# A change to a kernel

A Trainium2 kernel in raw Bass. Each change is traced through the code before it is run; then its result is given, and at the end why.

## The inputs

From the reference program:

~~~python
D_MODEL = 1024
BATCH = 1
SEQ = 512
DEPTH = 1
HEAD_DIM = 64
N_HEADS_A = 8
N_KV_A = 2
N_HEADS_B = 8
N_KV_B = 2
WIDTH_A = N_HEADS_A * HEAD_DIM
WIDTH_B = N_HEADS_B * HEAD_DIM
MIX_WIDTH = WIDTH_A + WIDTH_B
Q_BLOCK = 128
WINDOW = 128
GRID_W = 64
ROPE_THETA = 10000.0
EPS = 1e-6
D_FF = ((8 * D_MODEL + 3 * 256 - 1) // (3 * 256)) * 256
IN_COLS = (N_HEADS_A + 2 * N_KV_A + N_HEADS_B + 2 * N_KV_B) * HEAD_DIM
SPLITS = tuple(int(s) for s in np.cumsum([WIDTH_A, N_KV_A * HEAD_DIM, N_KV_A * HEAD_DIM,
                                           WIDTH_B, N_KV_B * HEAD_DIM])[:])
PLE_DIM = 256
D_POOL = D_MODEL // 2
POOL_WINDOWS = (2, 4, 8, 16)
N_POOL_GROUPS = len(POOL_WINDOWS)
POOL_GROUP_DIM = D_POOL // N_POOL_GROUPS
SB_HEADS = 8
SB_HEAD_DIM = 64
D_SB = SB_HEADS * SB_HEAD_DIM
D_FF_2 = ((8 * D_MODEL // 3 + 255) // 256) * 256
D_IN = D_POOL + 3 * D_SB + 2 * D_MODEL
RMS_EPS = 1e-6
_drawn_inputs = setup_inputs
def setup_inputs(seed=0):
    out = dict(first_inputs(seed))
    for name, value in second_inputs(seed + 1).items():
        if name != "x":
            out[name + "_2"] = value
    return out
def setup_inputs(seed=0):
    import zlib
    import numpy as np
    out = dict(_drawn_inputs(seed))
    spreads = {}
    factors = {'sink_b': 8.0,
     'norm_mix_2': 7.882,
     'pool_scale_2': 8.0,
     'norm_ffn_2': 19.236,
     'norm_ple_2': 64.0,
     'norm_final_2': 7.431,
     'p_2': 3.765,
     'w_ple_gate_2': 5.641,
     'w_ple_proj_2': 3.772}
    for name, (base, spread) in spreads.items():
        noise = np.random.default_rng([zlib.crc32(name.encode()), seed]).standard_normal(out[name].shape)
        drawn = base * np.exp(spread * noise) if base else spread * noise
        out[name] = __import__('jax').numpy.asarray(drawn.astype(out[name].dtype))
    for name, factor in factors.items():
        out[name] = (out[name] * factor).astype(out[name].dtype)
    return out
~~~

## The kernel

This version passes the check below. Parts that the changes do not touch are left out, as marked.

~~~python
D = 1024
S = 512
P = 128
KD = D // P
FF = 2816
KF = FF // P
HD = 64
NH = 8
NB = S // P
EPS = 1e-6
SCALE = HD ** -0.5
POOL_WINDOWS = (2, 4, 8, 16)
PADW = 16
RAW = 2048
NEG = -3.0e38
DOWN_TILES = KF // 2
UNITS_IN1, UNITS_OUT1 = 6, 4
UNITS_FF, UNITS_DOWN = 2 * (KF // 2), 2 * KD
UNITS_IN2, UNITS_BRANCH, UNITS_OUT2 = 16, 2, 4
U_IN1 = 0
U_OUT1 = U_IN1 + UNITS_IN1
U_FF1 = U_OUT1 + UNITS_OUT1
U_DOWN1 = U_FF1 + UNITS_FF
U_IN2 = U_DOWN1 + UNITS_DOWN
U_BRA = U_IN2 + UNITS_IN2
U_BRB = U_BRA + UNITS_BRANCH
# ... lines 27 to 29 left out
U_PLEG = U_DOWN2 + UNITS_DOWN
N_UNITS = U_PLEG + 4
SLOTS = 3
NORM_A_STEP = 44
LN_EXP, SILU, SIGMOID = "natural_log_exp_and_others", "silu_and_others", "sigmoid_and_others"
GAINS = ["norm_mix_pre", "norm_mix_post", "norm_ffn_pre", "norm_ffn_post", "norm_mix_2", "norm_ffn_2",
         "norm_ple_2", "norm_final_2", "group_norm_a", "group_norm_b", "pool_scale_2"]
GAIN_W = [KD] * 8 + [4] * 3
GAIN_AT = {n: sum(GAIN_W[:i]) for i, n in enumerate(GAINS)}
G_QN = sum(GAIN_W)
G_KN = G_QN + 1
G_QROT, G_KROT = G_QN + 2, G_QN + 3
G_SINK = G_QN + 4
G_COLS = G_SINK + NH
C_ID, C_ONE, C_TRI, C_NEG1, C_SMASK = (P * i for i in range(5))
C_INVC = 5 * P
C1_AT = C_INVC + 4 * PADW
C_HONE, C_ROT, C_MASK = C1_AT, C1_AT + P, C1_AT + 2 * P
C_COSA, C_SINA, C_COSB, C_SINB = (C1_AT + 4 * P + S * i for i in range(4))
C_COLS = C_SINB + S
SINK_AT = 3 * P
ORDER1 = [5, 4, 0, 10, 1, 2, 6, 3, 7, 8, 9, 11]
LATE1 = 9
LATE_ROT, LATE_ROPE, LATE_V = {9: 2, 10: 13, 11: 23}, {9: 4, 10: 15}, 25
V1 = [5, 11]
NORMED = [4, 0, 1, 2, 3]
ROPED = [c for c in ORDER1 if c not in V1]
ORDER2 = [*range(8, 12), *range(4, 8), *range(12, 16), *range(0, 4), *range(16, 32)]
STEPS = [(0, 2 * c + n, b, 0, NB) for c in range(NH // 2) for b in range(NB) for n in range(2)] + [
    (1, 2 * c + n, b, max(b - 1, 0), min(b + 2, NB)) for c in range(NH // 2) for b in range(NB) for n in range(2)]
def build(nc, xT, pT, weights, gains, consts, outT):
    import concourse.bass as bass
# ... lines 62 to 64 left out
    ACT = mybir.ActivationFunctionType
    ALU = mybir.AluOpType
    AX = mybir.AxisListType
    ctx = ExitStack()
    with ctx:
        def sb(name, shape, dt=f32, stack=ctx):
            return stack.enter_context(nc.sbuf_tensor(name, shape, dt))
        def sem(name):
            return ctx.enter_context(nc.semaphore(name))
        sb("first_row", [P, 224])
        X = sb("X", [P, KD, S])
# ... lines 76 to 78 left out
        with ExitStack() as attention:
            sb("w_hi_first", [P, 2, RAW], stack=attention)
            PT3 = sb("PT3", [P, NB, S], stack=attention)
        w_hi = [sb(f"w_hi{i}", [P, RAW], f32r) for i in range(SLOTS)]
        with ExitStack() as late_projection:
            sb("PP_front", [P, 4, S], stack=late_projection)
            wl = sb("wl", [P, 4, 2, 2 * P], f32r, late_projection)
        PP = sb("PP", [P, KD, S])
# ... lines 87 to 89 left out
        OB = sb("OB", [P, 4, S])
        ident = sb("ident", [P, P])
        ones = sb("ones", [P, P])
        gain = sb("gain", [P, G_COLS])
        stat = sb("stat", [P, 5, NB])
        sb("row_end", [P, 16])
        with ExitStack() as mixer:
# ... lines 97 to 103 left out
        with ExitStack() as shared:
            diag = sb("diag", [P, NB, P], stack=shared)
        factors_sb = sb("factors_sb", [P, S])
        with ExitStack() as lowpart:
            h_lo = sb("h_lo", [P, KD, S], f32r, lowpart)
        F = sb("F", [P, KD, S])
        with ExitStack() as highpart:
            OT = sb("OT", [P, 8, S], stack=highpart)
        h_hi = sb("h_hi", [P, KD, S], f32r)
        with ExitStack() as st:
# ... lines 114 to 118 left out
            QA = sb("QA", [P, NH // 2, S], stack=st)
            QB = sb("QB", [P, NH // 2, S], stack=st)
            KA = sb("KA", [P, 2, S], stack=st)
            KB = sb("KB", [P, 2, S], stack=st)
            prob = sb("prob", [P, 3, S], stack=st)
            VA = sb("VA", [P, NB, P], stack=st)
            VB = sb("VB", [P, NB, P], stack=st)
# ... lines 126 to 129 left out
            PT = sb("PT", [P, 2, NB, S], stack=st)
            ysq = sb("ysq", [P, 2, S], stack=st)
            rt = sb("rt", [P, 5, S], stack=st)
            ident_r = sb("ident_r", [P, P], f32r, st)
            mask_r = sb("mask_r", [P, 2, P], f32r, st)
            nmax = sb("nmax", [P, 64], stack=st)
            den = sb("den", [P, 64], stack=st)
# ... lines 137 to 140 left out
        with ExitStack() as st:
            with ExitStack() as st2:
                Q2 = sb("Q2", [P, 4, S], stack=st2)
                K2 = sb("K2", [P, 4, S], stack=st2)
                V2 = sb("V2", [P, NB, S], stack=st2)
                with ExitStack() as st3:
                    E2 = sb("E2", [P, 2, 1280], stack=st3)
# ... lines 148 to 158 left out
            GA = sb("GA", [P, KD, S], stack=st)
            GB = sb("GB", [P, KD, S], stack=st)
            UP = sb("UP", [P, 4, S], stack=st)
            inv_count = sb("inv_count", [P, 4 * PADW], stack=st)
            c2 = sb("c2", [P, 4 * P], f32r, st)
        with ExitStack() as st:
            OUT = sb("OUT", [P, KD, S], stack=st)
        ps = ctx.enter_context(nc.psum_tensor("ps", [P, 8, S], f32))
        R_BANK, SS_BANK, STEP_BANK = 4, 5, 6
        EPS_BANK, HSUM_BANK, SIDE_BANK = 3, 6, 7
# ... lines 169 to 205 left out
            def __init__(self, sem, base=0):
                self.sem, self.base = sem, base
            def __call__(self, n):
                return self.sem, self.base + n
        NORM_EVENTS = ("squares",
# ... lines 211 to 221 left out
        class Norm:
            def __init__(self, n, kind, before):
                self.n, self.before = n, before
                self.r_bank, self.ss_bank = R_BANK, SS_BANK
                (self.squares, self.summed, self.total, self.var, self.guess, self.diag, self.factor, self.f32,
                 self.hi, self.lo) = (Count(norm_sems[e], norm_counts[e]) for e in NORM_EVENTS)
                self.sums = n + (kind == "wide")
                n_f32 = {"split": n, "late": 1, "wide": 1, "added": n, "final": 0}[kind]
                self.factor_used = self.f32(n_f32)
                for e in NORM_EVENTS:
                    norm_counts[e] += (n if e == "squares" else self.sums if e == "summed" else
                                       n_f32 if e == "f32" else
                                       (n if kind in ("split", "late", "wide") else 0) if e in ("hi", "lo") else
                                       0 if kind == "wide" and e in ("diag", "factor") else 1)
        norms = []
        for n, kind in ((KD, "late"), (4, "split"), (4, "split"), (KD, "added"), (KD, "wide"), (KD, "added"),
                        (KD, "wide"), (KD, "wide"), (KD, "wide"), (KD, "final")):
            norms.append(Norm(n, kind, norms[-1] if norms else None))
        (n_mix_pre, n_group_a, n_group_b, n_mix_post, n_ffn_pre, n_ffn_post, n_mix2, n_ffn2, n_ple,
         n_final) = norms
        n_group_a.r_bank = n_group_a.ss_bank = n_mix_pre.r_bank = n_mix_pre.ss_bank = SIDE_BANK
        PHASES = [("in1", 12, "A", 3, 1), ("out1", KD, "A", 4, 1), ("plep", 4, "A", 4, 1), ("ff1", 2 * KF, "D", 4, 1),
# ... lines 244 to 246 left out
        PLEG_BANKS = (2, 3, 0, 1, 6, 7, 2, 3)
        GROUP, EVAC, BEFORE, BASE, BANK = {}, {}, {}, {}, {}
        counts, groups, users = {"A": 0, "D": 0}, 0, {}
        for phase, n, engines, banks, parts in PHASES:
            BASE[phase] = (groups, counts["A"], counts["D"])
            for j in range(n):
# ... lines 253 to 256 left out
                EVAC[phase, j] = (e, counts[e])
                bank = j + 2 if phase in ("ff1", "in2") and 4 <= j < 6 else j % banks
                if phase == "in2" and j >= 14:
                    bank = j - 8 if j < 16 else 7 if j % 4 == 1 else 6
                if phase == "pleg":
                    bank = PLEG_BANKS[j]
                BANK[phase, j] = bank
                BEFORE[phase, j] = users.get(bank) if bank < 4 or phase == "in2" and j in (14, 15) else None
                users[bank] = (e, counts[e])
        USED = []
        for phase, n, engines, banks, parts in PHASES:
# ... lines 268 to 275 left out
        block = ctx.enter_context(nc.Block())
        PT_slots = [PT[:, 0, :, :], PT[:, 1, :, :], w_raw[2][:, :].rearrange("p (k s) -> p k s", k=NB), PT3[:, :, :]]
        y_last = [sq[:, 1, :], hf[:, 0, :], hf[:, 1, :], sq[:, 0, :]]
        def y_of(j):
            return PP[:, j, :] if j < KD else y_last[j - KD]
        def rot_bank(j):
            return 4 + j % 2 if j < LATE1 else SIDE_BANK
        def tr_bank(s):
            return 4 + (s + 1) % 2
        def out_bank(c):
            return 6 if c < 7 else 5
        def roped_upto(j):
            return sum(c not in V1 for c in ORDER1[:j + 1])
        HALF = S // 2
        def half_of(i):
            return slice(i * HALF, (i + 1) * HALF)
        GATE_BANKS, SUM_BANKS, FACTOR_BANKS = (3, 6), (5, 7), (4, 0)
        def gcol(name, k):
            c = GAIN_AT[name] + k
            return gain[:, c:c + 1]
        X_PARTS = [(0, 1), (1, 2), (2, 4), (4, 6), (6, 8)]
        STORES = [(0, 0, 4), (0, 4, 8), (1, 0, 3), (1, 3, 5), (1, 5, 7), (1, 7, 8)]
        def store(i, k0, k1):
            return (outT[k0 * P:k1 * P, half_of(i)].rearrange("(k p) s -> p k s", p=P), OUT[:, k0:k1, half_of(i)])
        def landed(u):
            return raw_landed[u % SLOTS], 16 * (u // SLOTS + (u % SLOTS > 0))
        def quarter(t, q):
            return t[:, q * RAW // 4:(q + 1) * RAW // 4]
        def tiles_of(u):
            if U_DOWN1 <= u < U_IN2 or U_DOWN2 <= u < U_PLEG:
                return DOWN_TILES
            return 16
        @block.sync
        def _(sp):
            def load(u):
                slot, width = u % SLOTS, tiles_of(u) * P
                if u >= SLOTS:
                    sp.wait_ge(group_done, USED[u - SLOTS])
                if u == U_OUT1 + 2:
                    sp.wait_ge(av_done, NH)
                sp.dma_start(w_raw[slot][:, 0:width], weights[u, :, 0:width]).then_inc(raw_landed[slot], 16)
            for i, (k0, k1) in enumerate(X_PARTS):
                sp.dma_start(X[:, k0:k1, :], xT[k0 * P:k1 * P, :].rearrange("(k p) s -> p k s", p=P)
                             ).then_inc(x_landed[i], 16)
                if i != 1:
                    q = max(i - 1, 0)
                    sp.dma_start(quarter(w_raw[0], q), quarter(weights[0], q)).then_inc(first_landed[q], 16)
            for u in range(1, U_OUT1 + SLOTS):
# ... lines 324 to 326 left out
            for u in range(U_OUT1 + SLOTS, N_UNITS):
# ... lines 328 to 331 left out
                if u == U_IN2 + SLOTS:
                    sp.wait_ge(*n_mix2.total(1))
                    sp.dma_start(wq_raw[:, :], weights[N_UNITS + 1, :, 0:4 * P]).then_inc(wq_landed, 16)
            for n, (i, k0, k1) in enumerate(STORES):
                if n != len(STORES) - 2:
                    sp.wait_ge(out_ready, KD * i + k1)
                    sp.dma_start(*store(i, k0, k1)).then_inc(out_stored, 16)
            sp.wait_ge(out_stored, 16 * len(STORES))
        @block.gpsimd
        def _(pool):
            def sum_squares(nm):
                if nm.before is not None:
                    pool.wait_ge(*nm.before.total(1))
                nc.gpsimd.memset(sqsum[:, :], 0.0).then_inc(nm.summed.sem, 1)
                for j in range(nm.sums - 1):
                    pool.wait_ge(*nm.squares(j + 1))
                    pool.wait_ge(*nm.summed(j + 1))
                    nc.gpsimd.tensor_tensor(sqsum[:, :], sqsum[:, :], sq[:, j % 2, :], ALU.add
                                            ).then_inc(nm.summed.sem, 1)
            def zero_masked(t):
                for at in (0, 512, 896, 1024):
                    v = t[:, at:at + P]
                    last = nc.gpsimd.affine_select(out=v, in_=v, compare_op=ALU.is_gt, fill=0.0, base=0,
                                                   pattern=[[1, P]], channel_multiplier=-1)
                return last
# ... lines 357 to 366 left out
        def _(pe):
            def mm(out, lhsT, rhs, start=True, stop=True, loose=False):
                return nc.tensor.matmul(out, lhsT, rhs, start=start, stop=stop, skip_group_check=loose)
            def three(bank, slot, t, hi, lo, start, stop):
                whi = (wp_hi if slot is None else w_hi[slot])[:, t * P:(t + 1) * P]
                wlo = (wp_lo if slot is None else w_lo[slot])[:, t * P:(t + 1) * P]
                mm(ps[:, bank, :], whi, hi, start, False)
                mm(ps[:, bank, :], whi, lo, False, False)
                return mm(ps[:, bank, :], wlo, hi, False, stop)
            def wait_bank(phase, j):
                if BEFORE[phase, j]:
                    e, n = BEFORE[phase, j]
                    pe.wait_ge(evac_act if e == "A" else evac_dve, n)
            def group(slot, t0, ks, bank, hi, lo, start=True, stop=True, ready=None, hooks={}):
                for n, k in enumerate(ks):
                    if n in hooks:
                        hooks[n]()
                    if ready is not None:
                        pe.wait_ge(ready[0], ready[1] + k + 1)
                    last = three(bank, slot, t0 + n, hi[:, k, :], lo[:, k, :], start and n == 0,
                                 stop and n == len(ks) - 1)
                last.then_inc(group_done, 1)
            def first_units(phase, u, units, ks, hi, lo, readies, before={}, per=2):
                for n, (k, ready) in enumerate(zip(ks, readies)):
                    if n in before:
                        before[n]()
                    pe.wait_ge(*ready)
                    for j in range(per * units):
                        if n == 0:
                            wait_bank(phase, j)
                        if phase == "in1":
                            pe.wait_ge(first_lo, n // 2 + 1)
                        elif n == 0 and j % per == 0:
                            pe.wait_ge(lo_ready, u + j // per)
                        tile = 2 * n + j if phase == "in1" else j % per * len(ks) + n
                        last = three(BANK[phase, j], (u + j // per) % SLOTS, tile, hi[:, k, :], lo[:, k, :],
                                     n == 0, n == len(ks) - 1)
                        if n == len(ks) - 1:
                            last.then_inc(group_done, 1)
            def parts_of(count):
                return [count(k + 1) for k in KS]
            def unit(phase, u, j0, nchunks, ks, hi, lo, after=None, hooks={}):
                pe.wait_ge(lo_ready, u)
                for c in range(nchunks):
                    wait_bank(phase, j0 + c)
                    group(u % SLOTS, c * len(ks), ks, BANK[phase, j0 + c], hi, lo, hooks=hooks.get(j0 + c, {}))
                    if after:
                        after(j0 + c)
            def total(nm):
                if nm.before is None:
                    pe.wait_ge(c0_landed, 32)
                for src, ready, n in ((sqsum[:, :], nm.summed, nm.n), (sq[:, (nm.n - 1) % 2, :], nm.squares, nm.n)):
                    pe.wait_ge(*ready(n))
                    for b in range(NB):
                        last = mm(ps[:, nm.ss_bank, b:b + 1], src[:, b * P:(b + 1) * P], ones[:, 0:1],
                                  ready is nm.summed and b == 0, True, loose=True)
                last.then_inc(nm.total.sem, 1)
            def wide_total(nm):
                pe.wait_ge(*nm.summed(nm.sums))
                mm(ps[:, nm.ss_bank, :], ones[:, :], sqsum[:, :]).then_inc(nm.total.sem, 1)
            def factor(nm):
                pe.wait_ge(*nm.diag(1))
                if nm.before is not None:
                    pe.wait_ge(*nm.before.factor_used)
                mm(ps[:, nm.r_bank, :], ones[:, :], diag[:, :, :]).then_inc(nm.factor.sem, 1)
            KS = range(KD)
            def free_item(j):
                if j >= 0:
                    if ORDER1[j] in V1:
                        pe.wait_ge(v_ready, V1.index(ORDER1[j]) + 1)
                    else:
                        pe.wait_ge(roped, ROPED.index(ORDER1[j]) + 1)
            def item(j):
# ... lines 440 to 442 left out
                if j < LATE1:
                    free_item(j - 2)
                elif j > LATE1:
                    free_item(j - 1)
                if j == 0:
                    pe.wait_ge(c1_landed, 16)
                pe.wait_ge(evac_act, EVAC["in1", j][1])
                if c in V1:
                    for b in range(NB):
                        last = nc.tensor.transpose(ps[:, rot_bank(j), b * P:(b + 1) * P],
                                                   y_of(j)[:, b * P:(b + 1) * P], ident[:, :])
                    last.then_inc(vtr_done, 1)
                    return
                if c in NORMED:
                    n = NORMED.index(c)
                    if n:
                        pe.wait_ge(hvar_ready, n)
                    pe.wait_ge(ysq_ready, n + 1)
                    mm(ps[:, HSUM_BANK, :], c1[:, C_HONE - C1_AT:C_HONE - C1_AT + P], ysq[:, n % 2, :]
                       ).then_inc(hsum_done, 1)
                mm(ps[:, rot_bank(j), :], c1[:, C_ROT - C1_AT:C_ROT - C1_AT + P], y_of(j)).then_inc(rot_done, 1)
            def eps_row():
                pe.wait_ge(eps_diag, 1)
                mm(ps[:, EPS_BANK, :], ones[:, :], rt[:, 4, :]).then_inc(eps_ready, 1)
            def scores(t):
                if t >= 32:
                    return
                kind, h, b, k0, k1 = STEPS[2 * t]
                c = h // 2
                if t >= 2:
                    pe.wait_ge(exp_done, 2 * t - 2)
                else:
                    pe.wait_ge(evac_act, EVAC["in1", 10 + t][1])
                if kind == 0 and b == 0:
                    pe.wait_ge(roped, roped_upto(ORDER1.index(c)))
                    pe.wait_ge(keys_ready, 1)
                if t == 16:
                    pe.wait_ge(roped, len(ROPED))
                    pe.wait_ge(keys_ready, 2)
                    pe.wait_ge(v_ready, 2)
                q, k = (QA, KA) if kind == 0 else (QB, KB)
                w = (k1 - k0) * P
                at = SINK_AT - w if kind else 0
                if kind:
                    pe.wait_ge(sink_ready, 2 * (t - 16) + 2)
                for n in range(2):
                    r = slice(HD * n, HD * n + HD)
                    last = mm(ps[:, (2 * t + n) % 4, at:at + w], q[r, c, b * P:(b + 1) * P],
                              k[r, (c // 2 + n) % 2, k0 * P:k1 * P], True, kind == 0, loose=True)
                if kind:
                    for n in range(2):
                        bank = (2 * t + n) % 4
                        if b:
                            last = mm(ps[:, bank, at:at + P], ident_r[:, :], mask_r[:, 0, :], False, True, loose=True)
                        if b + 1 < NB:
                            last = mm(ps[:, bank, at + w - P:at + w], ident_r[:, :], mask_r[:, 1, :], False, True,
                                      loose=True)
                last.then_inc(s_done, 1)
            first_units("in1", 0, 1, KS, h_hi, h_lo, parts_of(n_mix_pre.lo))
            def beside(j):
                if j == 2:
                    total(n_mix_pre)
                if j == 3:
                    factor(n_mix_pre)
                for i in (0, 1) if j == 2 else (j - 1,) if j <= LATE1 else ():
                    item(i)
            for u in range(1, UNITS_IN1):
                unit("in1", u, 2 * u, 2, KS, h_hi, h_lo, after=beside, hooks={3: {3: eps_row}, 11: {4: lambda: scores(0)}})
            pe.wait_ge(v_ready, 1)
            def weighted(c, n):
                if n == 0:
                    if c:
                        pe.wait_ge(ot_ready, c)
                    else:
                        pe.wait_ge(hvar_ready, len(NORMED))
                    pe.wait_ge(pt_ready, 8 * (c + 1))
                order = ([(kb, 0, NB) for kb in range(NB)] if 2 * c < NH else
                         [(1, 0, 3), (0, 0, 2), (2, 1, 4), (3, 2, 4)])
                kb, q0, q1 = order[n]
                for g in (2 * c, 2 * c + 1):
                    r, v, kv = HD * (g % 2), (VA if g < NH else VB), (g % NH) // 4
                    part = mm(ps[r:r + HD, out_bank(c), q0 * P:q1 * P], v[:, kb, kv * HD:(kv + 1) * HD],
                              PT_slots[g % 4][:, kb, q0 * P:q1 * P], n == 0, n == len(order) - 1, loose=True)
                if n == len(order) - 1:
                    part.then_inc(av_done, 1)
            pe.wait_ge(masks_ready, 2)
            for s, (kind, h, b, k0, k1) in enumerate(STEPS):
                if s and s % 2 == 0:
                    scores(s // 2 + 1)
                if s >= 10 and s % 2 == 0:
                    weighted((s - 10) // 8, (s - 10) % 8 // 2)
                for j, at in LATE_ROT.items():
                    if s == at:
                        item(j)
                pe.wait_ge(pn_ready, s + 1)
                if s == 0:
                    free_item(LATE1 - 2)
                if s == 1:
                    free_item(LATE1 - 1)
                if s >= 2:
                    pe.wait_ge(pt_ready, s - 1)
                for kb in range(k0, k1):
                    last = nc.tensor.transpose(ps[:, tr_bank(s), (kb - k0) * P:(kb - k0 + 1) * P],
                                               prob[:, s % 3, (kb - k0) * P:(kb - k0 + 1) * P], ident[:, :])
                last.then_inc(tr_done, 1)
                if s == 0:
# ... lines 549 to 556 left out
            def total_group_b():
                pe.wait_ge(ot_ready, 8)
                total(n_group_b)
# ... lines 560 to 564 left out
            def ple_early(j0, j1):
                pe.wait_ge(p_lo_ready, 1)
                pe.wait_ge(wp_lo_ready, 1)
                for j in range(j0, j1):
                    wait_bank("plep", j)
                    group(None, 2 * j, range(2), BANK["plep", j], p_hi, p_lo)
            def ple_late(j):
                pe.wait_ge(wl_lo_ready, 1)
                wait_bank("plel", j)
                for k in range(2):
                    whi, wlo = (wl[:, j, part, k * P:(k + 1) * P] for part in range(2))
                    bank = ps[:, BANK["plel", j], :]
                    mm(bank, whi, p_hi[:, k, :], k == 0, False)
                    mm(bank, whi, p_lo[:, k, :], False, False)
                    last = mm(bank, wlo, p_hi[:, k, :], False, k == 1)
                last.then_inc(group_done, 1)
            def ffn(phase, down, u_ff, u_down, nm, mids0, wide):
# ... lines 582 to 598 left out
            ple_early(2, 4)
            ffn("ff1", "down1", U_FF1, U_DOWN1, n_ffn_pre, 0, True)
            ple_late(0)
            total(n_ffn_post)
# ... lines 603 to 606 left out
            def vee(i):
                pe.wait_ge(evac_dve, EVAC["in2", 8 + i][1])
                if i >= 2:
                    pe.wait_ge(v2_ready, i - 1)
                for b in range(NB):
                    last = nc.tensor.transpose(ps[:, 4 + i % 2, b * P:(b + 1) * P],
                                               hf[:, i % 2, b * P:(b + 1) * P], ident[:, :])
                last.then_inc(v2tr_done, 1)
            first_units("in2", U_IN2, 2, KS, h_hi, h_lo, parts_of(n_mix2.lo), {KD - 1: lambda: wide_total(n_mix2)})
            for u in range(2, 8):
                unit("in2", U_IN2 + u, 2 * u, 2, KS, h_hi, h_lo,
                     after=lambda j: vee(j - 9) if 9 <= j < 13 else None)
            def pool_map(i, bank):
                pe.wait_ge(wq_lo_ready, 1)
                pe.wait_ge(pl_lo_ready, i + 1)
                wt = slice(i * P, (i + 1) * P)
                mm(ps[:, bank, :], wq_hi[:, wt], pl_hi[:, i, :], True, False)
                mm(ps[:, bank, :], wq_hi[:, wt], pl_lo[:, i, :], False, False)
                mm(ps[:, bank, :], wq_lo[:, wt], pl_hi[:, i, :], False, True).then_inc(pool_done, 1)
            ZAT = [0, 512, 1024, 896]
            Z2 = [ps[:, 3 * n:3 * n + 3, :].rearrange("p b s -> p (b s)") for n in range(2)]
            def both_scores(i):
                if i:
                    pe.wait_ge(a_done, 2 * i)
                else:
                    pe.wait_ge(evac_dve, EVAC["in2", 13][1])
                    pe.wait_ge(v2_ready, 4)
                for kb in range(NB):
                    for n in range(2):
                        w, r = S - kb * P, slice(HD * n, HD * n + HD)
                        last = mm(Z2[n][:, ZAT[kb]:ZAT[kb] + w], K2[r, i, kb * P:(kb + 1) * P], Q2[r, i, kb * P:S],
                                  kb < 3, True, loose=True)
                last.then_inc(z_done, 1)
            def gate_chunk(j):
                if j < 18:
                    pe.wait_ge(evac_dve, EVAC["in2", j - 2][1])
                elif j % 4 == 1:
                    pe.wait_ge(ob_ready, (j - 16) // 4)
                else:
                    pe.wait_ge(evac_dve, EVAC["in2", j - (2 if j % 4 == 2 else 1)][1])
                if j % 2 == 0:
                    pe.wait_ge(lo_ready, U_IN2 + j // 2)
                group((U_IN2 + j // 2) % SLOTS, j % 2 * KD, KS, BANK["in2", j], h_hi, h_lo)
            def cumulate(h):
                Z = Z2[h % 2]
                for ready, e in ((sp_hi, E2_hi[:, h % 2, :]), (sp_lo, E2_lo[:, h % 2, :])):
                    pe.wait_ge(ready, h + 1)
                    for kb in range(NB):
                        for later in range(kb, NB):
                            w = S - later * P
                            o = ZAT[kb] + (later - kb) * P
                            last = mm(Z[:, o:o + w], c2[:, 0:P] if later == kb else c2[:, P:2 * P],
                                      e[:, ZAT[later]:ZAT[later] + w], False, True, loose=True)
                for kb in range(NB):
                    last = mm(Z[:, ZAT[kb]:ZAT[kb] + P], c2[:, 3 * P:4 * P], c2[:, 2 * P:3 * P], False, True,
                              loose=True)
                last.then_inc(cum_done, 1)
            def both_outputs(i):
                pe.wait_ge(a_done, 2 * i + 2)
                pe.wait_ge(pool_out, i + 1)
                for kb in range(NB):
                    for n in range(2):
                        w, r, h = S - kb * P, slice(HD * n, HD * n + HD), 2 * i + n
                        last = mm(ps[r, 7, kb * P:S], V2[:, kb, h * HD:(h + 1) * HD],
                                  A2[:, n, ZAT[kb]:ZAT[kb] + w], kb == 0, kb == 3, loose=True)
                last.then_inc(av2_done, 1)
            pe.wait_ge(c2_ready, 2)
# ... lines 674 to 691 left out
            for u in range(1, UNITS_OUT2):
                unit("out2", U_OUT2 + u, 2 * u, 2, KS, m_hi, m_lo)
            ffn("ff2", "down2", U_FF2, U_DOWN2, n_ffn2, KF, False)
            first_units("pleg", U_PLEG, 1, KS, h_hi, h_lo, parts_of(n_ple.lo))
            for u in range(1, 4):
                unit("pleg", U_PLEG + u, 2 * u, 2 if u < 3 else 1, KS, h_hi, h_lo,
                     hooks={2: {3: lambda: wide_total(n_ple)}})
            def final_part(i, src):
                for b in (2 * i, 2 * i + 1):
                    last = mm(ps[:, SUM_BANKS[i], b:b + 1], src[:, b * P:(b + 1) * P], ones[:, 0:1],
                              src is sums and b == 2 * i, True, loose=True)
                return last
            def final_factor(i):
                pe.wait_ge(*n_final.diag(i + 1))
                mm(ps[:, FACTOR_BANKS[i], 0:HALF], ones[:, :], diag[:, 2 * i:2 * i + 2, :]).then_inc(n_final.factor.sem, 1)
            slot = (U_PLEG + 3) % SLOTS
            wait_bank("pleg", 7)
            pe.wait_ge(evac_dve, EVAC["pleg", 4][1])
            for i in range(2):
                bank = ps[:, GATE_BANKS[i], half_of(i)]
                for k in KS:
                    t = slice((KD + k) * P, (KD + k + 1) * P)
                    mm(bank, w_hi[slot][:, t], h_hi[:, k, half_of(i)], k == 0, False)
                    mm(bank, w_hi[slot][:, t], h_lo[:, k, half_of(i)], False, False)
                    last = mm(bank, w_lo[slot][:, t], h_hi[:, k, half_of(i)], False, k == KD - 1)
                last.then_inc(half_done, 1)
            sums, square = sqsum[:, :], sq[:, 1, :]
# ... lines 719 to 727 left out
        def _(act):
            n_self = [0]
            def link(ins):
                n_self[0] += 1
                ins.then_inc(act_self, 1)
                act.wait_ge(act_self, n_self[0])
            def af(out, in_, func, **kw):
                return nc.scalar.activation(out, in_, func, **kw)
            def split(u):
                slot, width = u % SLOTS, tiles_of(u)
                act.wait_ge(*landed(u))
                af(w_hi[slot][:, 0:width * P], w_raw[slot][:, 0:width * P], ACT.Copy).then_inc(hi_ready, 1)
            def square(nm, j, src):
                if j >= 2:
                    act.wait_ge(*nm.summed(j))
                af(sq[:, j % 2, :], src, ACT.Square).then_inc(nm.squares.sem, 1)
            def tables(name):
                nc.scalar.preload_act_table_set(name)
            def guess(nm):
                act.wait_ge(*nm.var(1))
                link(af(stat[:, 1, :], stat[:, 0, :], ACT.Ln))
                af(stat[:, 2, :], stat[:, 1, :], ACT.Exp, scale=-0.5).then_inc(nm.guess.sem, 1)
            def high_one(nm, dst, k, n0):
                act.wait_ge(*nm.f32(k + 1))
                af(dst[:, n0 + k, :], hf[:, k % 2, :], ACT.Copy).then_inc(nm.hi.sem, 1)
            def high(nm, dst, n0=0):
                for k in range(nm.n):
                    high_one(nm, dst, k, n0)
            def late_part(nm, name, k):
                af(h_hi[:, k, :], X[:, k, :], ACT.Copy, scale=gcol(name, k)).then_inc(nm.hi.sem, 1)
                square(nm, k, X[:, k, :])
            def wide_guess(nm):
                act.wait_ge(*nm.var(1))
                link(af(hf[:, 1, :], hf[:, 0, :], ACT.Ln, scale=-2.0))
                af(hf[:, 1, :], hf[:, 1, :], ACT.Exp, scale=-0.5).then_inc(nm.guess.sem, 1)
# ... lines 763 to 783 left out
            def vee_block(j, b):
                c = ORDER1[j]
                v = af((VA if c == 5 else VB)[:, b, :], ps[:, rot_bank(j), b * P:(b + 1) * P], ACT.Copy,
                       scale=stat[:, 3, b:b + 1])
                if b == NB - 1:
                    v.then_inc(v_ready, 1)
            def finish(j):
                c = ORDER1[j]
                if c in V1:
                    act.wait_ge(vtr_done, V1.index(c) + 1)
                    act.wait_ge(*n_mix_pre.diag(1))
                    for b in range(NB):
                        vee_block(j, b)
                elif c in NORMED:
                    act.wait_ge(hvar_ready, NORMED.index(c) + 1)
                    link(af(rt[:, 3, :], rt[:, 2, :], ACT.Ln))
                    af(rt[:, 3, :], rt[:, 3, :], ACT.Exp, scale=-0.5).then_inc(hguess_ready, 1)
            def swap_keys(j):
                c = ORDER1[j]
                if c in (4, 10):
                    k = KA if c == 4 else KB
                    act.wait_ge(roped, ROPED.index(c) + 1)
                    for i in range(2):
                        last = af(k[HD * (1 - i):HD * (2 - i), 1, :], k[HD * i:HD * i + HD, 0, :], ACT.Copy)
                    last.then_inc(keys_ready, 1)
            act.wait_ge(c0_landed, 32)
            act.wait_ge(c1_landed, 16)
            af(ident_r[:, :], ident[:, :], ACT.Copy).then_inc(masks_ready, 1)
            af(mask_r[:, :, :], c1[:, C_MASK - C1_AT:C_MASK - C1_AT + 2 * P].rearrange("p (m c) -> p m c", m=2),
               ACT.Copy).then_inc(masks_ready, 1)
            def evacuate(j):
                c = ORDER1[j]
                act.wait_ge(group_done, GROUP["in1", j])
                if j == LATE1:
                    act.wait_ge(p_lo_ready, 1)
                if c in NORMED:
                    n = NORMED.index(c)
                    if n >= 2:
                        act.wait_ge(hsum_done, n - 1)
                    af(ysq[:, n % 2, :], ps[:, BANK["in1", j], :], ACT.Square).then_inc(ysq_ready, 1)
                af(y_of(j), ps[:, BANK["in1", j], :], ACT.Copy).then_inc(evac_act, 1)
# ... lines 825 to 840 left out
            def copy_pt(s):
                kind, h, b, k0, k1 = STEPS[s]
                c = s // 8
                act.wait_ge(tr_done, s + 1)
                if c >= 2 and s % 8 == 0:
                    act.wait_ge(av_done, c - 1)
                n = k1 - k0
                af(PT_slots[(2 * c + s % 2) % 4][:, k0:k1, b * P:(b + 1) * P],
                   ps[:, tr_bank(s), 0:n * P].rearrange("p (b c) -> p b c", b=n), ACT.Copy).then_inc(pt_ready, 1)
            def copy_out(c):
                act.wait_ge(av_done, c + 1)
                af(OT[:, c, :], ps[:, out_bank(c), :], ACT.Copy).then_inc(ot_ready, 1)
            def square_group(nm, c0, j):
                act.wait_ge(ot_ready, c0 + j + 1)
                square(nm, j, OT[:, c0 + j, :])
            for s, (kind, h, b, k0, k1) in enumerate(STEPS):
                w = (k1 - k0) * P + kind
                act.wait_ge(nmax_ready, s + 1)
                if s >= 3:
                    act.wait_ge(tr_done, s - 2)
                at = SINK_AT + 1 - w if kind else 0
                af(prob[:, s % 3, 0:w], ps[:, s % 4, at:at + w], ACT.Exp, bias=nmax[:, s:s + 1],
                   accum_out=den[:, s:s + 1]).then_inc(exp_done, 1)
                if s >= 2:
# ... lines 865 to 869 left out
                if s == LATE_V:
                    act.wait_ge(vtr_done, 2)
                if LATE_V <= s < LATE_V + NB:
                    vee_block(11, s - LATE_V)
                if NORM_A_STEP <= s < NORM_A_STEP + 4:
# ... lines 875 to 901 left out
            def ple_out(phase, j):
                act.wait_ge(group_done, GROUP[phase, j])
                af(PP[:, j + 4 * (phase == "plel"), :], ps[:, BANK[phase, j], :], ACT.Copy).then_inc(evac_act, 1)
# ... lines 905 to 914 left out
            def ffn(phase, u_ff, mids0, nm, wide):
                for i in range(KF // 2):
                    if i or not wide:
                        split(u_ff + 2 * i + 2)
                    for c in range(2):
                        act.wait_ge(evac_dve, EVAC[phase, 4 * i + c][1])
                        af(sq[:, c, :], sq[:, c, :], ACT.Silu).then_inc(silu_ready, 1)
                    for c in range(2):
                        act.wait_ge(prod_ready, mids0 + 2 * i + 1 + c)
                        af(mid_hi[:, 2 * i + c, :], hf[:, c, :], ACT.Copy).then_inc(prod_hi, 1)
                    split(u_ff + 2 * i + 3)
            tables(SILU)
            ffn("ff1", U_FF1, 0, n_ffn_pre, True)
            tables(LN_EXP)
            def down_chunk(phase, u0, j, epilogue):
                split(u0 + 2 * j + 2)
                split(u0 + 2 * j + 3)
                act.wait_ge(group_done, GROUP[phase, j])
                epilogue(j)
            def down1(j):
                square(n_ffn_post, j, ps[:, j % 2, :])
                af(F[:, j, :], ps[:, j % 2, :], ACT.Copy).then_inc(evac_act, 1)
# ... lines 937 to 950 left out
            def finish_vee(i):
                act.wait_ge(v2tr_done, i + 1)
                af(V2[:, :, i * P:(i + 1) * P], ps[:, 4 + i % 2, :].rearrange("p (b c) -> p b c", b=NB),
                   ACT.Copy).then_inc(v2_ready, 1)
            for u in range(2, 8):
# ... lines 956 to 967 left out
            def copy_ob(c):
                act.wait_ge(av2_done, c + 1)
                af(OB[:, c, :], ps[:, 7, :], ACT.Copy).then_inc(ob_ready, 1)
            def pl_high(i):
                act.wait_ge(pooled, i + 1)
                af(pl_hi[:, i, :], UP[:, i, :], ACT.Copy).then_inc(pl_hi_ready, 1)
            def pool_scaled(i):
                act.wait_ge(pool_done, i + 1)
                af(UP[:, i, :], ps[:, 7, :], ACT.Copy, scale=gcol("pool_scale_2", i)
                   ).then_inc(pool_out, 1)
            def ya_high(i):
                act.wait_ge(pool_out, i + 1)
                act.wait_ge(group_done, GROUP["in2", 31])
                af(h_hi[:, i, :], UP[:, i, :], ACT.Copy).then_inc(ya_hi, 1)
# ... lines 982 to 1004 left out
            def yb_high(i):
                act.wait_ge(ob_ready, i + 1)
                act.wait_ge(group_done, GROUP["in2", 31])
                af(h_hi[:, 4 + i, :], OB[:, i, :], ACT.Copy).then_inc(yb_hi, 1)
# ... lines 1009 to 1034 left out
            def down2(j):
                act.wait_ge(evac_dve, EVAC["down2", j][1])
                late_part(n_ple, "norm_ple_2", j)
# ... lines 1038 to 1049 left out
            def half_gate(i):
                act.wait_ge(half_in, i + 1)
                af(hf[:, 1, half_of(i)], hf[:, 1, half_of(i)], ACT.Sigmoid).then_inc(gate_ready, 1)
            def half_square(i):
                act.wait_ge(half_added, i + 1)
                if i == 0:
                    act.wait_ge(*n_final.summed(KD - 1))
                af(sq[:, 1, half_of(i)], X[:, KD - 1, half_of(i)], ACT.Square).then_inc(n_final.squares.sem, 1)
            def half_guess(i):
                b = slice(2 * i, 2 * i + 2)
                act.wait_ge(*n_final.var(i + 1))
                link(af(stat[:, 1, b], stat[:, 0, b], ACT.Ln))
                af(stat[:, 2, b], stat[:, 1, b], ACT.Exp, scale=-0.5).then_inc(n_final.guess.sem, 1)
# ... lines 1063 to 1071 left out
            i, k0, k1 = STORES[-2]
            act.wait_ge(out_ready, KD * i + k1)
            act.dma_start(*store(i, k0, k1)).then_inc(out_stored, 16)
        @block.vector
        def _(dve):
            n_self = [0]
            def mark(ins):
                n_self[0] += 1
                ins.then_inc(dve_self, 1)
                return n_self[0]
            def link(ins):
                dve.wait_ge(dve_self, mark(ins))
            def tt(out, a, b, op):
                return nc.vector.tensor_tensor(out, a, b, op)
            def ts(out, a, s1, op0, s2=None, op1=None):
                return (nc.vector.tensor_scalar(out, a, s1, s2, op0, op1) if op1 is not None
                        else nc.vector.tensor_scalar(out, a, s1, None, op0))
            def stt(out, a, s, b, op0, op1):
                return nc.vector.scalar_tensor_tensor(out=out, in0=a, scalar=s, in1=b, op0=op0, op1=op1)
            def low(out, full, hi):
                return tt(out, full, hi.bitcast(f32), ALU.subtract)
            def split(u):
                slot, width = u % SLOTS, tiles_of(u)
                dve.wait_ge(hi_ready, u)
                low(w_lo[slot][:, 0:width * P], w_raw[slot][:, 0:width * P], w_hi[slot][:, 0:width * P]
                    ).then_inc(lo_ready, 1)
            def refine(out, v, r0):
                link(stt(out, v, -0.5, r0, ALU.mult, ALU.mult))
                link(tt(out, out, r0, ALU.mult))
                return stt(out, out, 1.5, r0, ALU.add, ALU.mult)
            def variance(nm, width=D):
                dve.wait_ge(*nm.total(1))
                ts(stat[:, 0, :], ps[:, nm.ss_bank, 0:NB], 1.0 / width, ALU.mult, EPS, ALU.add
                   ).then_inc(nm.var.sem, 1)
            def wide_factors(nm):
                dve.wait_ge(*nm.total(1))
                ts(hf[:, 0, :], ps[:, nm.ss_bank, :], -0.5 / D, ALU.mult, -0.5 * EPS, ALU.add).then_inc(nm.var.sem, 1)
                dve.wait_ge(*nm.guess(1))
                link(tt(hf[:, 0, :], hf[:, 0, :], hf[:, 1, :], ALU.mult))
                link(tt(hf[:, 0, :], hf[:, 0, :], hf[:, 1, :], ALU.mult))
                stt(factors_sb[:, :], hf[:, 0, :], 1.5, hf[:, 1, :], ALU.add, ALU.mult).then_inc(nm.f32.sem, 1)
                dve.wait_ge(*nm.f32(1))
            def factors(nm):
                dve.wait_ge(*nm.guess(1))
                link(refine(stat[:, 3, :], stat[:, 0, :], stat[:, 2, :]))
                for b in range(NB):
                    last = ts(diag[:, b, :], ident[:, :], stat[:, 3, b:b + 1], ALU.mult)
                last.then_inc(nm.diag.sem, 1)
            def apply_one(nm, src, name, dst_hi, dst_lo, k, n0):
                if k < nm.n:
                    if k == 0:
                        dve.wait_ge(*nm.factor(1))
                    if k >= 2:
                        dve.wait_ge(*nm.lo(k - 1))
                    stt(hf[:, k % 2, :], src[:, k, :], gcol(name, k), ps[:, nm.r_bank, :], ALU.mult, ALU.mult
                        ).then_inc(nm.f32.sem, 1)
                if k:
                    dve.wait_ge(*nm.hi(k))
                    low(dst_lo[:, n0 + k - 1, :], hf[:, (k - 1) % 2, :], dst_hi[:, n0 + k - 1, :]
                        ).then_inc(nm.lo.sem, 1)
            def apply(nm, src, name, dst_hi, dst_lo, n0=0):
                for k in range(nm.n + 1):
                    apply_one(nm, src, name, dst_hi, dst_lo, k, n0)
            def late_low(nm, name, k):
                dve.wait_ge(*nm.hi(k + 1))
                stt(h_lo[:, k, :], X[:, k, :], gcol(name, k), h_hi[:, k, :].bitcast(f32), ALU.mult, ALU.subtract
                    ).then_inc(nm.lo.sem, 1)
            def scaled(bank, out, scale=None):
                if scale is None:
                    return tt(out, bank, factors_sb[:, :], ALU.mult)
                return stt(out, bank, scale, factors_sb[:, :], ALU.mult, ALU.mult)
            def apply_post(nm, f, name, added, late, late_name, u_split):
                dve.wait_ge(*nm.factor(1))
                for k in range(KD + 1):
# ... lines 1146 to 1153 left out
                    if k < KD:
                        dve.wait_ge(*nm.f32(k + 1))
                        tt(X[:, k, :], X[:, k, :], step, ALU.add).then_inc(x_new[0], 1)
                split(u_split)
            dve.wait_ge(gain_landed, 16)
# ... lines 1159 to 1176 left out
            def scale_tables():
                dve.wait_ge(*n_mix_pre.factor(1))
                for at in (C_COSB - C1_AT, C_SINB - C1_AT):
                    last = tt(c1[:, at:at + S], c1[:, at:at + S], ps[:, SIDE_BANK, :], ALU.mult)
                last.then_inc(n_mix_pre.f32.sem, 1)
                dve.wait_ge(*n_mix_pre.f32(1))
# ... lines 1183 to 1237 left out
            def negmax(s):
                if s >= 64:
                    return
                kind, h, b, k0, k1 = STEPS[s]
                dve.wait_ge(s_done, s // 2 + 1)
                at, end = (SINK_AT - (k1 - k0) * P, SINK_AT + 1) if kind else (0, S)
                nc.vector.tensor_reduce(nmax[:, s:s + 1], ps[:, s % 4, at:end], AX.X, ALU.max,
                                        negate=True).then_inc(nmax_ready, 1)
            negmax(0)
            negmax(1)
            split(UNITS_IN1 + 1)
            for s, (kind, h, b, k0, k1) in enumerate(STEPS):
                w = (k1 - k0) * P
                dve.wait_ge(exp_done, s + 1)
                if s + 4 < 64 and STEPS[s + 4][0]:
                    at = G_SINK + STEPS[s + 4][1]
                    nc.vector.tensor_copy(ps[:, s % 4, SINK_AT:SINK_AT + 1], gain[:, at:at + 1]).then_inc(sink_ready, 1)
                link(nc.vector.reciprocal(rden[:, s:s + 1], den[:, s:s + 1]))
                ts(prob[:, s % 3, 0:w], prob[:, s % 3, 0:w], rden[:, s:s + 1], ALU.mult).then_inc(pn_ready, 1)
# ... lines 1257 to 1310 left out
            def chunk2(j):
                dve.wait_ge(group_done, GROUP["in2", j])
                if 10 <= j < 12:
                    dve.wait_ge(v2tr_done, j - 9)
                dst = (K2[:, j, :] if j < 4 else Q2[:, j - 4, :] if j < 8 else hf[:, j % 2, :] if j < 12 else
                       UP[:, j - 12, :] if j < 16 else (GA if j < 24 else GB)[:, j % 8, :])
                scaled(ps[:, BANK["in2", j], :], dst, SCALE if 4 <= j < 8 else None).then_inc(evac_dve, 1)
# ... lines 1318 to 1346 left out
            def softplus(h):
                dve.wait_ge(ln_done, h + 1)
                e = E2[:, h % 2, :]
                stt(e, Z2[h % 2], 0.0, e, ALU.max, ALU.add).then_inc(sp_ready, 1)
            def softplus_low(h):
                dve.wait_ge(sp_hi, h + 1)
                low(E2_lo[:, h % 2, :], E2[:, h % 2, :], E2_hi[:, h % 2, :]).then_inc(sp_lo, 1)
# ... lines 1354 to 1408 left out
            def gate_in(j):
                dve.wait_ge(group_done, GROUP["pleg", j])
                if j >= 2:
                    dve.wait_ge(x_new[1], j - 1)
                scaled(ps[:, BANK["pleg", j], :], hf[:, j % 2, :]).then_inc(evac_dve, 1)
            def gate_out(j):
                dve.wait_ge(gate_ready, j + 1)
                link(tt(hf[:, j % 2, :], hf[:, j % 2, :], PP[:, j, :], ALU.mult))
                tt(X[:, j, :], X[:, j, :], hf[:, j % 2, :], ALU.add).then_inc(x_new[1], 1)
# ... lines 1418 to 1424 left out
            def half_gate_in(i):
                dve.wait_ge(half_done, i + 1)
                tt(hf[:, 1, half_of(i)], ps[:, GATE_BANKS[i], half_of(i)], factors_sb[:, half_of(i)], ALU.mult
                   ).then_inc(half_in, 1)
            def half_gate_out(i):
                h = half_of(i)
                dve.wait_ge(gate_ready, KD + i)
                link(tt(hf[:, 1, h], hf[:, 1, h], PP[:, KD - 1, h], ALU.mult))
                tt(X[:, KD - 1, h], X[:, KD - 1, h], hf[:, 1, h], ALU.add).then_inc(half_added, 1)
            def half_variance(i):
                b = slice(2 * i, 2 * i + 2)
                dve.wait_ge(*n_final.total(i + 1))
                ts(stat[:, 0, b], ps[:, SUM_BANKS[i], b], 1.0 / D, ALU.mult, EPS, ALU.add).then_inc(n_final.var.sem, 1)
            def half_factors(i):
                b = slice(2 * i, 2 * i + 2)
                dve.wait_ge(*n_final.guess(i + 1))
                link(refine(stat[:, 3, b], stat[:, 0, b], stat[:, 2, b]))
                for c in (2 * i, 2 * i + 1):
                    last = ts(diag[:, c, :], ident[:, :], stat[:, 3, c:c + 1], ALU.mult)
                last.then_inc(n_final.diag.sem, 1)
            def half_apply(i, k0, k1):
                dve.wait_ge(*n_final.factor(i + 1))
                for k in range(k0, k1):
                    stt(OUT[:, k, half_of(i)], X[:, k, half_of(i)], gcol("norm_final_2", k),
                        ps[:, FACTOR_BANKS[i], 0:HALF], ALU.mult, ALU.mult).then_inc(out_ready, 1)
# ... lines 1450 to 1489 left out
def tiles(w, order=None):
    k, n = w.shape
    t = w.reshape(k // P, P, n // P, P).transpose(2, 0, 1, 3)
    return t if order is None else t[order]
def pack(ts, per):
    import numpy as np
    ts = ts.reshape(-1, per, P, P).transpose(0, 2, 1, 3).reshape(-1, P, per * P)
    return np.pad(ts, ((0, 0), (0, 0), (0, RAW - per * P)))
def pack_pairs(a, b):
    import numpy as np
    return np.stack([pack(tiles(a), 16), pack(tiles(b), 16)], 1).reshape(-1, P, RAW)
def kernel(**inputs):
# ... lines 1502 to 1536 left out
    args = [nc.dram_tensor(n, v.shape, mybir.dt.from_np(v.dtype), kind="ExternalInput").ap()
            for n, v in arrays.items()]
    args.append(nc.dram_tensor("out_t", (D, S), mybir.dt.float32, kind="ExternalOutput").ap())
# ... lines 1540 to 1543 left out
~~~

## The check

Each version is built for the chip and then run in the instruction-level simulator with its race detector on. The run must end, and the outputs must be finite and agree with the reference within bounds. A version can fail by a data race, a semaphore race, a deadlock, NaN or inf, wrong values, a read of memory that it has not written, or a refusal by the build. The simulator fills memory that was never written with NaN and refuses most reads of bytes that still belong to an earlier tile.

## Change 1, to the kernel above

~~~diff
--- before.py
+++ after.py
@@ -485,18 +485,18 @@
                 at = SINK_AT - w if kind else 0
                 if kind:
                     pe.wait_ge(sink_ready, 2 * (t - 16) + 2)
+                if kind:
+                    for n in range(2):
+                        bank = ps[:, (2 * t + n) % 4, at:at + w].rearrange("p (j c) -> p j c", c=P)
+                        i0, i1 = (0 if b else 1), (2 if b + 1 < NB else 1)
+                        step = max(k1 - k0 - 1, 1)
+                        mm(bank[:, i0 * step:i1 * step:step, :] if i1 - i0 == 2 else bank[:, i0 * step, :],
+                           ident_r[:, :], mask_r[:, i0:i1, :] if i1 - i0 == 2 else mask_r[:, i0, :],
+                           True, False, loose=True)
                 for n in range(2):
                     r = slice(HD * n, HD * n + HD)
                     last = mm(ps[:, (2 * t + n) % 4, at:at + w], q[r, c, b * P:(b + 1) * P],
-                              k[r, (c // 2 + n) % 2, k0 * P:k1 * P], True, kind == 0, loose=True)
-                if kind:
-                    for n in range(2):
-                        bank = (2 * t + n) % 4
-                        if b:
-                            last = mm(ps[:, bank, at:at + P], ident_r[:, :], mask_r[:, 0, :], False, True, loose=True)
-                        if b + 1 < NB:
-                            last = mm(ps[:, bank, at + w - P:at + w], ident_r[:, :], mask_r[:, 1, :], False, True,
-                                      loose=True)
+                              k[r, (c // 2 + n) % 2, k0 * P:k1 * P], kind == 0, True, loose=True)
                 last.then_inc(s_done, 1)
             first_units("in1", 0, 1, KS, h_hi, h_lo, parts_of(n_mix_pre.lo))
             def beside(j):
~~~

### Trace

1. The diff is one hunk in `scores(t)`.
 - Added: when `kind` is 1, for n = 0, 1, one mask matmul comes first with `ident_r` and one or two blocks of `mask_r`. It goes into bank (2t+n)%4 of `ps`, over `at:at+w` viewed as blocks of P, with start=True and stop=False.
 - Altered: the score matmul has start = (`kind == 0`) and stop=True.
 - Removed: the trailing mask matmuls, up to two per head, with start=False.
 - No semaphore, buffer or wait line changes, and `last.then_inc(s_done, 1)` now always sits on the n=1 score.

2. Trips for the mask position. `STEPS` with kind 1 begins at s=32, so t runs from 16 to 31, with b = 0, 1, 2, 3 for each c.
 - b=0: k0=0, k1=2, w=256, at=384-256=128. i0=1, i1=2, step=1, so the output is `bank[:, 1, :]`, columns 256..383, and the mask is `mask_r[:, 1, :]`. The old line wrote `at + w - P` = 256 with mask 1, which matches.
 - b=1: k0=0, k1=3, w=384, at=0, i0=0, i1=2, step=2. Blocks 0 and 2 (columns 0..127 and 256..383) get masks 0 and 1. The old lines wrote at 0 and at 256, the same.
 - b=2: k0=1, k1=4, with the same numbers as b=1.
 - b=3: k0=2, k1=4, w=256, at=128, i0=0, i1=1, step=1, giving block 0, columns 128..255, with mask 0. The old line used `at` = 128, the same.

3. Is the slice for b=1 legal? It reads `bank[:, 0:4:2, :]` on a dimension of size 3, since w=384 gives three blocks. The stop 4 is beyond 3. Under ordinary Python slicing it clamps to 0:3:2 and picks blocks 0 and 2, a count of 2, matching `mask_r[:, 0:2, :]`. The addresses named are columns 0..127 and 256..383, inside the bank. Whether the builder objects to the stop value itself is not shown by any printed line. The bytes accessed stay in bounds, so this remains a residual risk and not a finding.

4. Operand shapes. The output is [128, 2, 128] with a block step of 256 fp32, and the moving operand is [128, 2, 128] of f32r. That is 256 columns in one 2 KiB bank, under the limit of 512. Both `ident_r` and `mask_r` are f32r, as in the old call. A stepped output stays in the partition's free dimension and dim 0 is one row per partition, so it is legal; it costs at most speed.

5. Does the score accumulate correctly where the mask did not write? For b=1 the middle block, columns 128..255, has no mask. The Trainium skill's PSUM page states that a `first_mm` matmul clears the bits of the whole bank on the quadrants written, and that a later matmul without it adds where the bit is set and overwrites where it is clear.
 - The mask matmul has M=128, hence all four quadrants are cleared. Its own columns are set.
 - The score, start=False, adds on columns 0..127 and 256..383, and overwrites 128..255.
 - For b=0, columns 128..255 are overwritten and 256..383 are added.

 Old scores from step t-2 in that bank therefore do not leak into the middle block. The kernel depends on the same rule in `weighted`: (1, 0, 3) starts over columns 0..383, then (2, 1, 4) first writes 384..511 with start=False.

6. Do two groups share a bank while open? n=0 uses bank (2t)%4 and n=1 uses (2t+1)%4. At t=16 these are 0 and 1; at t=17 they are 2 and 3. Each bank receives exactly one start, before its one score, so the second mask's clear falls in another bank and cannot wipe the first's bits.

7. Does the start disturb the sink column? `SINK_AT` is 384, and every `at + w` equals 384, so neither matmul writes column 384. The clear takes bits and leaves data. DVE wrote the sink with `tensor_copy(ps[:, s % 4, SINK_AT:SINK_AT + 1], ...)`, and `negmax` reads `at:385` as data, so the sink survives.

8. Ordering at the first write. The first writer of the bank is now the mask matmul. It stands after `pe.wait_ge(exp_done, 2 * t - 2)` and after `pe.wait_ge(sink_ready, 2 * (t - 16) + 2)`.
 - t=16: exp_done ≥ 30 covers steps 28 and 29, the last readers of banks 0 and 1. sink_ready ≥ 2 covers the writes made at s=28 and 29.
 - t=24: exp_done ≥ 46 covers steps 44 and 45, and sink_ready ≥ 18.
 - t=31: exp_done ≥ 60 covers 58 and 59, and sink_ready ≥ 32, the total of 32 window steps.

 `negmax` of those steps precedes their exp through `nmax_ready`. No ACT or DVE access to the bank remains open, so a bank conflict is closed by those two waits.

9. Are the mask and identity ready? ACT writes `ident_r` and `mask_r`, each with `masks_ready` +1. PE executes `pe.wait_ge(masks_ready, 2)` before the step loop, and scores of kind 1 are called only inside that loop. That closes it.

10. PE neighbours. The order is mask A, mask B, score A (rows 0..63), score B (rows 64..127). The masks use all 128 rows, so a score shares rows with the preceding mask, and the two half-row scores go to different banks. No different disjoint row tiles meet in one bank. The TensorE page says matmuls start and end in program order, so mask A lands before score A, and `s_done` on score B covers everything before it. The count remains one per t, which is what `dve.wait_ge(s_done, s // 2 + 1)` expects.

11. Do values change? Each column is the same sum of mask and score in the other order. Where the mask is zero, the result is the score; where it is large and negative, the score adds to a huge negative number either way. How the mask constants are built is left out, but both versions use the same `mask_r`. The fp32 score matmul takes start=False: if it runs in several passes, the first overwrites clear columns and later ones add.

12. Weighing. No race, hang or wrong-value path was found. The riskiest access is the score matmul with start=False over the unmasked middle block, closed by the preceding mask's `True, False, loose=True`, which clears the whole bank's bits. The stop of 4 on a size-3 dimension at b=1 is the one item the printed lines cannot settle, and a refusal by the build would be the alternative. The forecast is that the version passes.

Verdict before the run: it passes the check (chance of passing: 77 in 100).

### Result

The version was refused by the build.

~~~text
IndexError: slice (Some(0), Some(4), Some(2)) for dimension 1 is out of range [0, 3] for [128, 3, 128]
  line 1540, in kernel: build(nc, *args)
  line 366, in build: @block.tensor
  line 531, in _: scores(s // 2 + 1)
  line 493, in scores: mm(bank[:, i0 * step:i1 * step:step, :] if i1 - i0 == 2 else bank[:, i0 * step, :],
~~~

## Trying a fix

Step 3 named this risk: at b=1 the slice `i0 * step:i1 * step:step` is 0:4:2, the message's Some(0), Some(4), Some(2), on dimension 1 of [128, 3, 128]. The builder does not clamp. The stop must be one past the last block, (i1 - 1) * step + 1 = 3.

~~~diff
--- before.py
+++ after.py
@@ -491,5 +491,5 @@
                         i0, i1 = (0 if b else 1), (2 if b + 1 < NB else 1)
                         step = max(k1 - k0 - 1, 1)
-                        mm(bank[:, i0 * step:i1 * step:step, :] if i1 - i0 == 2 else bank[:, i0 * step, :],
+                        mm(bank[:, i0 * step:(i1 - 1) * step + 1:step, :] if i1 - i0 == 2 else bank[:, i0 * step, :],
                            ident_r[:, :], mask_r[:, i0:i1, :] if i1 - i0 == 2 else mask_r[:, i0, :],
                            True, False, loose=True)
~~~

For b=1 and b=2 the slice becomes 0:3:2, in range, and names blocks 0 and 2, two blocks for the two of `mask_r`. The single-block branch indexes 1 or 0 of two blocks. The remaining risk is that the stepped output of the mask matmul, or the score's start=False over the unwritten middle block, meets another refusal. The written-bit rule and the unchanged waits make a pass likely. Chance of passing: 84 in 100.

The patched version passed the check.

The run confirms that the stop `(i1 - 1) * step + 1` is accepted, and that masks first with `True, False, loose=True`, then scores on top, give values within the bounds; the patched version was not run on a chip. The patch cures the fault for the check, adds no order and gives up no part of the change. No other printed slice needs the same mend.

## Why change 1 failed

The deciding rule is that the builder checks the stop of a slice against the dimension and does not clamp it as Python does. It comes from the message; no printed line states it. Before the change no stepped slice was taken here: the mask matmuls wrote `at:at + P` and `at + w - P:at + w`, two plain slices whose stops are at most `SINK_AT`, inside the bank's 512 columns.

On a chip. The build refuses this version, so no program exists and nothing reaches a chip.

The trace in hindsight. Step 3 went wrong. It computed the slice and the size correctly, then said that "Under ordinary Python slicing it clamps to 0:3:2" and filed the matter as "a residual risk and not a finding". Clamping was assumed for an access-pattern object that is not a Python list. The slices whose bounds the printed lines give, such as `k0:k1` or `at:at + w`, stop within their dimension, so nothing printed relied on clamping and an out-of-range stop had no support. Step 12 did name a build refusal as the alternative, yet ranked it below a pass.

Step 10's "score B covers everything before it" and the accumulation argument of step 5 fit the patched version, which keeps that order and passed.

To carry over. When a change slices an access pattern with a computed stop, work out the stop for each trip and compare it with the dimension's size; this builder refuses a stop past the end instead of clamping it.
